# Two-layer modulated transformer with attention, dense feed-forward and mixture of experts

A Trainium2 kernel in raw Bass, and a series of changes to it. Each change is traced through the code, then its result is given.

The kernel runs two layers over 256 tokens held as two tiles of 128 partitions: each layer normalises, projects, attends and mixes, and then runs a dense feed-forward (first layer) or eight expert slots plus up to three overflow slots (second layer). SP streams weights into a ring of three buffers `W`; ACT rounds each part to a high half, DVE and Pool share the subtraction that gives the low half, and PE multiplies with the halves into the eight banks of `ps`. The parts have one running number, so `hi_done`, `lo_done`, `lop_done` and `parts_used` count them in the same order on every engine. The expert stage picks rows of `xn` for each slot, gathers them through `ps`, runs seven blocks per slot and adds the combined result to `x`. Apart from PE's own sequence of accumulating matmuls, order between engines and between dependent instructions of one engine comes from explicit semaphore waits.

## The inputs

The reference program's inputs, by name, type and shape:

~~~text
x: float32 [1, 256, 1024]
c: float32 [1, 1024]
positions: int32 [1, 256]
ada_w: float32 [2, 1024, 6144]
ada_b: float32 [2, 6144]
norm_mix_g: float32 [2, 1024]
norm_ffn_g: float32 [2, 1024]
w_in: float32 [2, 1024, 2304]
w_out: float32 [2, 1024, 1024]
sink: float32 [2, 8]
lam_q1: float32 [2, 64]
lam_k1: float32 [2, 64]
lam_q2: float32 [2, 64]
lam_k2: float32 [2, 64]
subln_g: float32 [2, 128]
ffn_w_gate: float32 [1, 1024, 3584]
ffn_w_up: float32 [1, 1024, 3584]
ffn_w_down: float32 [1, 3584, 1024]
router_w: float32 [1, 1024, 8]
moe_w_gate: float32 [1, 8, 1024, 3584]
moe_w_up: float32 [1, 8, 1024, 3584]
moe_w_down: float32 [1, 8, 3584, 1024]
final_g: float32 [1024]
~~~

## The kernel

This version passes the check below. Parts that the changes do not touch are left out, as marked.

~~~python
import math
from contextlib import ExitStack
import numpy as np
import concourse.bass as bass
from concourse import mybir
ALU = mybir.AluOpType
ACT = mybir.ActivationFunctionType
AX_X = mybir.AxisListType.X
F32 = mybir.dt.float32
F32R = mybir.dt.float32r
I32 = mybir.dt.int32
U32 = mybir.dt.uint32
P = 128
D = 1024
SEQ = 256
DEPTH = 2
NT = SEQ // P
KD = D // P
HEAD = 64
HALF = HEAD // 2
EPS = 1e-6
N_WIN = 8
N_DIFF = 4
WIN_WIDTH = 512
IN_COLS = 2304
D_FF = 3584
BLOCK = 512
NB = D_FF // BLOCK
HB = BLOCK // 2
N_EXP = 8
MAX_OVER = 3
N_SLOT = N_EXP + MAX_OVER
SCALE = HEAD ** -0.5
MASKED = -1e30
ROUNDER = 12582912.0
TWO_PI_PARTS = (6.28125, 0.0019350051879882812, 3.0199159819567e-07)
CH = 4096
PART = CH // 2
PARTS = 6
IN_CHUNKS = 5
OUT_CHUNKS = 2
ADA_CHUNKS = 12
RING = 3
ADA_FIRST = 4
ADA_LATER = [[(0, n) for n in range(ADA_FIRST, ADA_CHUNKS)] + [(1, n) for n in range(ADA_FIRST)],
             [(1, n) for n in range(ADA_FIRST, ADA_CHUNKS)]]
ADA_STEP = [0, 0, 1] + [2 * (i - 2) for i in range(3, ADA_CHUNKS)]
IN_PARTS, OUT_PARTS = 2 * IN_CHUNKS, 2 * OUT_CHUNKS
IN_BASE = [0, IN_PARTS + OUT_PARTS + NB * PARTS]
OUT_BASE = [b + IN_PARTS for b in IN_BASE]
FF_BASE = [b + OUT_PARTS for b in OUT_BASE]
UNITS = 16
ROPE_GROUPS = [[(0, 8, 0)], [(0, 2, 4), (256, 4, 6)], [(0, 8, 8)], [(0, 4, 12)], []]
V_GROUPS = [[], [(128, 128, 0)], [], [(256, 256, 128)], [(0, 256, 384)]]
QK_TILES = 14
def pair(i):
    return (i + 4) % 8
def tiles_of(n):
    return (1, 0) if n == 2 * DEPTH else (0, 1)
# ... lines 60 to 89 left out
def build(nc, x_in, c_in, positions, inv_freq, ada_w, ada_b, mix_g, ffn_g, w_in, w_out, sink,
# ... lines 91 to 93 left out
    with ExitStack() as ctx:
        top = [(nc.sbuf_base + 63) // 64 * 64]
        def region(nbytes):
            at = top[0]
            top[0] += (nbytes + 31) // 32 * 32
            return at
        def place(name, shape, dtype, at=None):
            words = int(np.prod(shape[1:]))
            size = words * 4
            return nc.alloc_sbuf_tensor_at(name, shape, dtype, offset=region(size) if at is None else at)
        W = place("weights", [P, RING, CH], F32)
# ... lines 105 to 111 left out
        x = place("x", [P, NT, D], F32)
        xn = place("xn", [P, NT, D], F32)
        hTh = place("hT_hi", [P, KD, SEQ], F32R)
        hTl = place("hT_lo", [P, KD, SEQ], F32R)
        at = region(3 * 512 * 4)
        modrow = place("modrow", [P, 3, 512], F32, at)
        ysb = place("ysb", [P, D], F32, at)
        gate = place("gate", [P, 2, D], F32)
        fing = place("fing", [P, D], F32)
        at = at_work = region(17 * 1024)
        v = place("v", [P, NT, 640], F32, at)
        scores = place("scores", [P, 2, 2, SEQ], F32, at + 5120)
        rope_a = place("rope_a", [P, 512], F32, at + 5120)
        rope_b = place("rope_b", [P, 512], F32, at + 5120 + 2048)
        E = place("E", [P, 2, 2, SEQ], F32, at + 9216)
        tmp = place("tmp", [P, 2, 512], F32, at + 9216)
        PT = place("PT", [P, 2, 4, P], F32, at + 13312)
# ... lines 129 to 164 left out
        A = place("A", [P, DEPTH, 2, KD], F32)
# ... lines 166 to 195 left out
        rank = place("rank", [P, N_EXP + 1], F32)
        sel = place("sel", [P, MAX_OVER, N_EXP], F32)
        prod = place("prod", [P, 5, N_EXP], F32)
        posr = place("posr", [P, NT], F32)
        tabf = place("tabf", [P, 2, 4], F32)
        table = place("table", [P, 2, 4], I32)
        done_mark = place("done_mark", [P, 1 + NT], F32)
        assert top[0] <= nc.sbuf_usable_end, top[0]
        ps = ctx.enter_context(nc.psum_tensor("ps", [P, 8, 512], F32))
        def sem(name):
            return ctx.enter_context(nc.semaphore(name))
        w_loaded = [sem(f"w_loaded{i}") for i in range(RING)]
        rows_loaded, x_loaded, consts_loaded, late_loaded = sem("rows_loaded"), sem("x_loaded"), sem("consts_loaded"), sem("late_loaded")
# ... lines 209 to 225 left out
        x_ffn, tile_ps = sem("x_ffn"), sem("tile_ps")
        rw_hi, rw_lo, logit_ps, logits_copied = (
            sem("rw_hi"), sem("rw_lo"), sem("logit_ps"), sem("logits_copied"))
        gap_ready, gap_exp, chosen_ready, pos_ps, routed = (
            sem("gap_ready"), sem("gap_exp"), sem("chosen_ready"), sem("pos_ps"), sem("routed"))
        pick_ready, gather_ps, xs_ready = sem("pick_ready"), sem("gather_ps"), sem("xs_ready")
        slot_hi, slot_lo, pickw_ready = sem("slot_hi"), sem("slot_lo"), sem("pickw_ready")
        pickT_ps, pickT_ready, y_ready = sem("pickT_ps"), sem("pickT_ready"), sem("y_ready")
        comb_ps, x_added, moe_done = sem("comb_ps"), sem("x_added"), sem("moe_done")
        dve_step, out_ready, out_written = sem("dve_step"), sem("out_ready"), sem("out_written")
        def bias_loads(layer, rounds):
            src = ada_b[layer].rearrange("(r g n) -> g r n", r=3, g=4)
            return [(modrow[32 * g:32 * g + 32, rounds, :], src[g][rounds].partition_broadcast(32))
                    for g in range(4)]
        row_loads = [
# ... lines 241 to 251 left out
        CONSTS = 16 * len(const_loads)
        SETUP = 9
# ... lines 254 to 258 left out
                    u.rearrange("e (k p) (j n) -> e j p k n", p=P, n=BLOCK),
                    d.rearrange("e (j k p) n -> e j p k n", p=P, k=BLOCK // P))
        dense_v, moe_v = ff_views(w_gate, w_up, w_down), ff_views(moe_gate[0], moe_up[0], moe_down[0])
        hg_ff = [t[:].rearrange("p c (k g n) -> p c k g n", k=4, g=2) for t in (Hg, Lg)]
        hd_ff = [t[:].rearrange("p (k n) -> p k n", n=D) for t in (Hd, Ld)]
        def split_views(hslot, off, n, pool):
            a, b = (off + n * 11 // 16, off + n) if pool else (off, off + n * 11 // 16)
            return slice(a, b)
        def halves(hslot):
            return (Hg[:, hslot, :], Lg[:, hslot, :]) if hslot < 2 else (Hd[:], Ld[:])
        def straight_parts(kind, layer, c):
            base = IN_BASE[layer] + 2 * c + (IN_PARTS if kind == "out" else 0)
            n = PART if kind == "out" or c < IN_CHUNKS - 1 else PART // 2
            i = c + (IN_CHUNKS if kind == "out" else 0)
            hslot = 2 if (kind, c) == ("out", 1) else i % 2
            for h in range(2):
                if hslot == 2:
                    freed = 0
                elif i >= 2:
                    freed = base + h - 3
                elif layer:
                    freed = FF_BASE[0] + PARTS * (NB - 1) + 2 * i + h + 1
                else:
                    freed = 0
                yield base + h, plan[(kind, layer, c)][0], hslot, h * n, n, freed
        block = ctx.enter_context(nc.Block())
        NEW_KINDS = [[(0, (0, 2))], [(0, (2, 6)), (1, (0, 2))], [(1, (2, 6))]]
# ... lines 286 to 288 left out
        def _(sp):
# ... lines 290 to 318 left out
            def mixer(layer):
# ... lines 320 to 322 left out
                columns_out(layer, 1)
            def blocks(views, e, base, first):
                gate_v, up_v, down_v = views
                with sp.Fori(0, NB) as j:
                    for c in range(2):
                        value = (first + j) * PARTS + (base - PARTS + 2 * c + 2)
                        sp.wait_ge(hi_done, value)
                        sp.wait_ge(lo_done, value)
                        sp.wait_ge(lop_done, value)
                        dst = W[:, c, :].rearrange("p (k g n) -> p k g n", k=4, g=2)
                        for g, view in enumerate((gate_v, up_v)):
                            src = view[bass.ds(e, 1), bass.ds(j, 1), :, 4 * c:4 * c + 4, :]
                            sp.dma_start(dst[:, :, g, :], src.rearrange("a b p k n -> p (a b k) n")).then_inc(
                                w_loaded[c], 16)
                    value = (first + j) * PARTS + base
                    sp.wait_ge(hi_done, value)
                    sp.wait_ge(lo_done, value)
                    sp.wait_ge(lop_done, value)
                    src = down_v[bass.ds(e, 1), bass.ds(j, 1), :, :, :]
                    sp.dma_start(W[:, 2, :].rearrange("p (k n) -> p k n", n=D),
                                 src.rearrange("a b p k n -> p (a b k) n")).then_inc(w_loaded[2], 16)
# ... lines 344 to 359 left out
            for i, t in enumerate(tiles_of(2 * DEPTH)):
                sp.wait_ge(out_ready, i + 1)
                sp.dma_start(out[0, t * P:t * P + P, :], xn[:, t, :]).then_inc(out_written, 16)
            sp.wait_ge(out_written, 16 * NT)
        @block.gpsimd
        def _(pool):
            pool.memset(ident[:], 0.0).then_inc(setup_done, 1)
            pool.memset(mask[:], 0.0).then_inc(setup_done, 1)
            pool.memset(ones[:], 1.0).then_inc(setup_done, 1)
            pool.memset(half_neg[:], -0.5).then_inc(setup_done, 1)
            pool.wait_ge(setup_done, 4)
            pool.affine_select(out=ident[:], in_=ident[:], compare_op=ALU.not_equal, fill=1.0, base=0,
                               pattern=[[-1, P]], channel_multiplier=1).then_inc(setup_done, 1)
# ... lines 373 to 378 left out
            pool.iota(iota_row[:], pattern=[[1, P]], base=0, channel_multiplier=0,
                      allow_small_or_imprecise_dtypes=True).then_inc(setup_done, 1)
            def low(q, wslot, hslot, off, n):
                at = split_views(hslot, off, n, True)
                hi, lo = halves(hslot)
                pool.wait_ge(hi_done, q + 1)
                pool.tensor_tensor(lo[:, at], W[:, wslot, at], hi[:, at].bitcast(F32),
                                   ALU.subtract).then_inc(lop_done, 1)
            def straight(kind, layer, c):
                for q, wslot, hslot, off, n, _ in straight_parts(kind, layer, c):
                    low(q, wslot, hslot, off, n)
            def low_part(base, b, i):
                low(b * PARTS + (base + i), i // 2, i // 2, (i % 2) * PART, PART)
            def blocks(base, first):
                with pool.Fori(0, NB - 1) as j:
                    for i in range(4, PARTS):
                        low_part(base, first + j, i)
                    for i in range(4):
                        low_part(base, first + (j + 1), i)
                for i in range(4, PARTS):
                    low_part(base, first + (NB - 1), i)
# ... lines 400 to 402 left out
            def norm(n):
                for i, t in enumerate(tiles_of(n)):
                    pool.wait_ge(ms_done, NT * n + i + 1)
                    pool.tensor_tensor(rstd[:, t:t + 1], ms[:, t:t + 1], half_neg[:, 0:1], ALU.pow).then_inc(
                        rstd_done, 1)
            for layer in range(DEPTH):
                if layer:
                    straight("in", layer, 0)
                norm(2 * layer)
                for c in range(1 if layer else 0, IN_CHUNKS):
                    straight("in", layer, c)
                straight("out", layer, 0)
                for t in range(NT):
                    pool.wait_ge(dms_done, NT * layer + t + 1)
                    four = slice(N_DIFF * t, N_DIFF * t + N_DIFF)
                    pool.tensor_tensor(rstd_d[:, four], ms_d[:, four], half_neg[:, four],
                                       ALU.pow).then_inc(drstd_done, 1)
                straight("out", layer, 1)
# ... lines 421 to 427 left out
            blocks(FF_BASE[1], (N_EXP - 1) * NB)
            pool.wait_ge(table_ready, 1)
            with pool.Fori(0, MAX_OVER) as o:
                used = pool.value_load(table[0:1, 1, bass.ds(o, 1)], min_val=0, max_val=1)
# ... lines 432 to 436 left out
        def _(act):
# ... lines 438 to 446 left out
            act.activation(vecrows[0:KD, :], vecrows[0:KD, :], ACT.Silu).then_inc(vec_silu, 1)
            def high(q, wslot, hslot, off, n, loaded, freed):
                act.wait_ge(w_loaded[wslot], loaded)
                if not isinstance(freed, int) or freed > 0:
                    act.wait_ge(parts_used, freed)
                act.activation(halves(hslot)[0][:, off:off + n], W[:, wslot, off:off + n],
                               ACT.Copy).then_inc(hi_done, 1)
            def straight(kind, layer, c):
                for q, wslot, hslot, off, n, freed in straight_parts(kind, layer, c):
                    high(q, wslot, hslot, off, n, plan[(kind, layer, c)][2], freed)
            def square(n):
                done, first, step = ((x_loaded, 16 * NT, 0), (x_mixed, 3, 1), (x_ffn, 2, 2), (x_mixed, 7, 1),
                                     (moe_done, 1, 1))[n]
                for i, t in enumerate(tiles_of(n)):
                    act.wait_ge(done, first + i * step)
                    act.activation(xn[:, t, :], x[:, t, :], ACT.Square,
                                   accum_out=ssq[:, t:t + 1]).then_inc(sq_done, 1)
            def split_transposed(n):
                for kk in range(KD // 2):
                    act.wait_ge(tr_copied, 4 * n + kk + 1)
                    act.activation(hTh[:, 2 * kk:2 * kk + 2, :],
                                   tmp[:, kk % 2, :].rearrange("p (k n) -> p k n", k=2),
                                   ACT.Copy).then_inc(tr_hi, 1)
# ... lines 470 to 507 left out
            def high_part(base, loads, b, i):
                per = 32 if i < 4 else 16
                high(None, i // 2, i // 2, (i % 2) * PART, PART,
                     b * per + (loads[i // 2] + per), b * PARTS + (base + i - 5))
            def blocks(base, first, loads, nu, split=True, follows=False, ahead=None, mid=None, last=None):
                part = lambda b, i: high_part(base, loads, b, i)
                def silu(b, i):
# ... lines 515 to 519 left out
                def turned(b, i):
                    act.wait_ge(at_ps, b * nu + (U0[nu] + i + 1))
                    act.activation(aTh[:, i % 2, :, :],
                                   ps[:, 6 + i % 2, 0:2 * P].rearrange("p (k n) -> p k n", k=2),
                                   ACT.Copy).then_inc(at_hi, 1)
                def one(b, is_first, is_last):
                    whole = is_first and not split
                    more = follows or not is_last
# ... lines 528 to 566 left out
            def gathered(n):
                act.wait_ge(gather_ps, n)
                for k in range(KD):
                    a = act.activation(xsT[:, k, :], ps[:, 2 + k // 4, (k % 4) * P:(k % 4) * P + P], ACT.Identity,
# ... lines 571 to 573 left out
            def input_high():
                act.activation(hTh[:, :, 0:P], xsT[:], ACT.Copy).then_inc(slot_hi, 1)
            def slot(s, split, follows):
                def turned_rows():
                    act.wait_ge(pickT_ps, s + 1)
                    act.activation(pickT[:], ps[:, 2, 0:NT * P].rearrange("p (t n) -> p t n", t=NT),
                                   ACT.Copy).then_inc(pickT_ready, 1)
                    act.wait_ge(slot_lo, s + 1)
                blocks(FF_BASE[1], s * NB, plan["experts"], 2, split, follows,
                       turned_rows, lambda: gathered(s + 2), input_high)
            square(0)
            act.wait_ge(arg_ready, 1)
            act.activation(cosF[:, :, 0, :], arg[:, 1], ACT.Sin).then_inc(sin_done, 1)
            act.activation(cosF[:, :, 1, :], arg[:, 1], ACT.Sin).then_inc(sin_done, 1)
            act.activation(sinS[:, :, 1, :], arg[:, 0], ACT.Sin).then_inc(sin_done, 1)
            act.wait_ge(lam_dot, 1)
            act.activation(lame[:], lams[:], ACT.Exp).then_inc(lam_exp, 1)
            for layer in range(DEPTH):
                straight("in", layer, 0)
                if layer:
                    square(2 * layer)
                split_transposed(3 * layer)
                for c in range(1, IN_CHUNKS):
                    straight("in", layer, c)
                straight("out", layer, 0)
                if not layer:
                    act.wait_ge(cols_ps, 1)
                    for dst, src in bias_loads(1, slice(0, 1)):
                        act.dma_start(dst, src).then_inc(bias_loaded, 16)
                attention(layer)
                split_transposed(3 * layer + 1)
                gates(layer)
                if not layer:
                    act.wait_ge(late_loaded, 32)
                    act.activation(rwh[:], rw[:], ACT.Copy).then_inc(rw_hi, 1)
                    act.wait_ge(cols_ps, 2)
                    for dst, src in bias_loads(1, slice(1, 3)):
                        act.dma_start(dst, src).then_inc(bias_loaded, 16)
                straight("out", layer, 1)
                act.wait_ge(parts_used, OUT_BASE[layer])
                for i in range(4):
                    high_part(FF_BASE[layer], plan["experts" if layer else "dense"], 0, i)
                square(2 * layer + 1)
                split_transposed(3 * layer + 2)
                if not layer:
                    blocks(FF_BASE[0], 0, plan["dense"], 4)
                else:
# ... lines 621 to 635 left out
        def _(dve):
            step = Count(dve_step)
            def then(instruction):
                dve.wait_ge(dve_step, step.mark(instruction))
            def low(q, wslot, hslot, off, n):
                at = split_views(hslot, off, n, False)
                hi, lo = halves(hslot)
                dve.wait_ge(hi_done, q + 1)
                dve.tensor_tensor(lo[:, at], W[:, wslot, at], hi[:, at].bitcast(F32),
                                  ALU.subtract).then_inc(lo_done, 1)
            def straight(kind, layer, c):
                for q, wslot, hslot, off, n, _ in straight_parts(kind, layer, c):
                    low(q, wslot, hslot, off, n)
            def setup():
                dve.wait_ge(consts_loaded, CONSTS)
                then(dve.tensor_copy(pos_f[:], pos_i[:]))
                for t in range(NT):
                    i = dve.tensor_scalar(ang[:, t, :], inv[:], pos_f[:, t:t + 1], None, ALU.mult)
                then(i)
                for which, quarter in ((0, 0.0), (1, 0.25)):
                    then(dve.tensor_scalar(turns[:], ang[:], 1.0 / (2 * math.pi), quarter, ALU.mult, ALU.add))
                    then(dve.tensor_scalar(turns[:], turns[:], ROUNDER, None, ALU.add))
                    then(dve.tensor_scalar(turns[:], turns[:], -ROUNDER, None, ALU.add))
                    src = ang[:]
                    for part in TWO_PI_PARTS:
                        then(dve.scalar_tensor_tensor(out=arg[:, which], in0=turns[:], scalar=-part, in1=src,
                                                      op0=ALU.mult, op1=ALU.add))
                        src = arg[:, which]
                    then(dve.tensor_scalar(arg[:, which], src, quarter * 2 * math.pi, None, ALU.add))
                    i = dve.tensor_scalar(arg[:, which], src, 3.1415925, -3.1415925, ALU.min, ALU.max)
                    if which:
                        i.then_inc(arg_ready, 1)
                    else:
                        then(i)
                for i in range(2):
                    then(dve.tensor_tensor(lamv[:, 2 * i, :], lamv[:, 2 * i, :], lamv[:, 2 * i + 1, :], ALU.mult))
                    last = dve.reduce_sum(lams[:, i, :], lamv[:, 2 * i, :].rearrange("p (l n) -> p l n", l=DEPTH), AX_X)
                last.then_inc(lam_dot, 1)
                dve.wait_ge(lam_exp, 1)
                then(dve.tensor_tensor(neglam[:], lame[:, 1, :], lame[:, 0, :], ALU.subtract))
                for layer in range(DEPTH):
                    start = 0.8 - 0.6 * math.exp(-0.3 * layer)
                    dve.tensor_scalar(neglam[:, layer:layer + 1], neglam[:, layer:layer + 1], -start, None, ALU.add)
                    dve.tensor_scalar(subgs[:, layer, :], subg[:, layer, :], 1.0 - start, None, ALU.mult)
                dve.tensor_scalar(negsink[:], sinks[:], -1.0, None, ALU.mult)
                dve.wait_ge(sin_done, 3)
                then(dve.tensor_scalar(sinS[:, :, 0, :], sinS[:, :, 1, :], -1.0, None, ALU.mult))
# ... lines 683 to 686 left out
            def mod_round(layer, r):
                dve.wait_ge(ada_used, ADA_CHUNKS * layer + 4 * r + 4)
                dve.wait_ge(bias_loaded, 64 * (1 + layer + (1 if layer and r else 0)))
                dve.tensor_tensor(modrow[:, r, :], ps[:, 2, :], modrow[:, r, :], ALU.add).then_inc(mod_ready, 1)
            def mod_columns(n):
                dve.wait_ge(cols_ps, n + 1)
                for layer, (a, b) in NEW_KINDS[n]:
                    i = dve.tensor_copy(modc[:, layer, a:b], ps[:, 0, KD * a:KD * b].rearrange(
                        "p (a k) -> p a k", a=b - a))
                then(i)
                for layer, (a, b) in NEW_KINDS[n]:
                    f = 0 if a == 0 else 1
                    g = KD * (1 + 2 * f + layer)
                    i = dve.scalar_tensor_tensor(out=A[:, layer, f, :], in0=modc[:, layer, 3 * f + 1, :], scalar=1.0,
                                                 in1=vcols[:, g:g + KD], op0=ALU.add, op1=ALU.mult)
                i.then_inc(cols_ready, 1)
                dve.wait_ge(cols_ready, n + 1)
            def normalise(n):
                for i, t in enumerate(tiles_of(n)):
                    dve.wait_ge(sq_done, NT * n + i + 1)
                    dve.tensor_scalar(ms[:, t:t + 1], ssq[:, t:t + 1], 1.0 / D, EPS, ALU.mult,
                                      ALU.add).then_inc(ms_done, 1)
                for i, t in enumerate(tiles_of(n)):
                    dve.wait_ge(rstd_done, NT * n + i + 1)
                    if n < 4:
                        dve.tensor_scalar(xn[:, t, :], x[:, t, :], rstd[:, t:t + 1], None, ALU.mult).then_inc(xn_done, 1)
                    else:
                        dve.scalar_tensor_tensor(out=xn[:, t, :], in0=x[:, t, :], scalar=rstd[:, t:t + 1],
                                                 in1=fing[:], op0=ALU.mult, op1=ALU.mult).then_inc(out_ready, 1)
            def split_transposed(n, f):
                for kk in range(KD // 2 + 1):
                    if kk < KD // 2:
                        dve.wait_ge(tr_ps, 4 * n + kk + 1)
                        if kk >= 2:
                            dve.wait_ge(tr_hi, 4 * n + kk - 1)
                            dve.wait_ge(tr_lo, 4 * n + kk - 1)
                        if f is None:
                            i = dve.tensor_copy(tmp[:, kk % 2, :], ps[:, 2 + kk % 2, :])
                        else:
                            for h in range(2):
                                k = 2 * kk + h
                                i = dve.tensor_scalar(tmp[:, kk % 2, h * SEQ:h * SEQ + SEQ],
                                                      ps[:, 2 + kk % 2, h * SEQ:h * SEQ + SEQ],
                                                      A[:, n // 3, f, k:k + 1], modc[:, n // 3, 3 * f, k:k + 1],
                                                      ALU.mult, ALU.add)
                        i.then_inc(tr_copied, 1)
                    if kk:
                        kp = kk - 1
                        dve.wait_ge(tr_hi, 4 * n + kp + 1)
                        dve.tensor_tensor(hTl[:, 2 * kp:2 * kp + 2, :],
                                          tmp[:, kp % 2, :].rearrange("p (k n) -> p k n", k=2),
                                          hTh[:, 2 * kp:2 * kp + 2, :].bitcast(F32), ALU.subtract).then_inc(tr_lo, 1)
            def rope(layer, c, t):
                if t == 0:
                    dve.wait_ge(proj_ps, IN_CHUNKS * layer + c + 1)
                else:
                    dve.wait_ge(parts_used, IN_BASE[layer] + 2 * c + 2)
# ... lines 744 to 845 left out
            def mixed(layer):
                low_part(FF_BASE[layer], 0, 0)
                low_part(FF_BASE[layer], 0, 1)
                for c in range(OUT_CHUNKS):
# ... lines 850 to 857 left out
                    if c == 0:
                        low_part(FF_BASE[layer], 0, 2)
                        low_part(FF_BASE[layer], 0, 3)
            def low_part(base, b, i):
                low(b * PARTS + (base + i), i // 2, i // 2, (i % 2) * PART, PART)
            def blocks(base, first, nu, split=True, follows=False, summed=None, earlier=None, later=None,
                       ahead=None):
                part = lambda b, i: low_part(base, b, i)
                def gated(b, i):
                    dve.wait_ge(silu_done, b * nu + (U0[nu] + i + 1))
                    dve.tensor_tensor(act_sb[:, i % 2, :], sg[:, i % 2, :], ps[:, 4 + i % 2, HB:2 * HB],
                                      ALU.mult).then_inc(act_done, 1)
                def turned(b, i):
                    dve.wait_ge(at_hi, b * nu + (U0[nu] + i + 1))
                    dve.tensor_tensor(aTl[:, i % 2, :, :],
                                      ps[:, 6 + i % 2, 0:2 * P].rearrange("p (k n) -> p k n", k=2),
                                      aTh[:, i % 2, :, :].bitcast(F32), ALU.subtract).then_inc(at_lo, 1)
                def one(b, is_first, is_last):
                    whole = is_first and not split
                    more = follows or not is_last
                    if whole:
                        for i in range(4):
                            part(b, i)
                        gated(b, 0)
                        if earlier:
                            earlier()
                        part(b, 4)
                    else:
                        part(b, 4)
                        if is_first and earlier:
                            earlier()
                        part(b, 5)
                        gated(b, 0)
                    for i in range(1, nu - 1):
                        turned(b, i - 1)
                        gated(b, i)
                    turned(b, nu - 2)
                    if whole:
                        part(b, 5)
                    if more:
                        part(b + 1, 0)
# ... lines 899 to 904 left out
                    if is_first and later:
                        later()
                    if is_last and ahead:
                        ahead()
                    if more:
                        part(b + 1, 2)
                        part(b + 1, 3)
                one(first + 0, True, False)
                with dve.Fori(0, NB - 2) as j:
                    one(first + (j + 1), False, False)
                one(first + (NB - 1), False, True)
            def dense_out():
                for t in range(NT):
                    if t == 0:
                        dve.wait_ge(tile_ps, 1)
                    else:
                        dve.wait_ge(parts_used, FF_BASE[0] + NB * PARTS)
                    for h in range(2):
                        cols = slice(512 * h, 512 * h + 512)
                        then(dve.tensor_tensor(tmp[:, h, :], ps[:, 2 * t + h, :], gate[:, 1, cols], ALU.mult))
                        dve.tensor_tensor(x[:, t, cols], x[:, t, cols], tmp[:, h, :], ALU.add).then_inc(x_ffn, 1)
# ... lines 926 to 933 left out
            def route():
# ... lines 935 to 965 left out
                then(dve.tensor_scalar(posS[:, :, 0:N_EXP], wtmp[:], -1.0, None, ALU.add))
                picks(pick, 0, False).then_inc(pick_ready, 1)
                then(dve.tensor_scalar(over[:], ps[:, 5, 2 * N_EXP:3 * N_EXP], float(P), None, ALU.is_gt))
                then(dve.memset(rank[:, 0:1], 0.0))
# ... lines 970 to 989 left out
            def input_low():
                dve.tensor_tensor(hTl[:, :, 0:P], xsT[:], hTh[:, :, 0:P].bitcast(F32),
                                  ALU.subtract).then_inc(slot_lo, 1)
            def gated_output(n):
                dve.wait_ge(parts_used, n * (NB * PARTS) + FF_BASE[1])
                for h in range(2):
                    i = dve.tensor_tensor(ysb[:, 512 * h:512 * h + 512], ps[:, h, :],
                                          gate[:, 1, 512 * h:512 * h + 512], ALU.mult)
                i.then_inc(y_ready, 1)
            def add_to_x(n, marks=False):
                for i in range(4):
                    t, cols = 1 - i // 2, slice(512 * (i % 2), 512 * (i % 2) + 512)
                    dve.wait_ge(comb_ps, n * 4 + (i - 3))
                    dve.wait_ge(x_added, n * 4)
                    dve.tensor_tensor(x[:, t, cols], x[:, t, cols], ps[:, i, :], ALU.add).then_inc(x_added, 1)
                    if marks and i % 2:
                        dve.memset(done_mark[:, t + 1:t + 2], 0.0).then_inc(moe_done, 1)
            def slot(s, first, split, follows):
                def next_rows():
                    dve.wait_ge(gather_ps, s + 1)
                    picks(pick, s + 1, False).then_inc(pick_ready, 1)
                    picks(pickw, s, True).then_inc(pickw_ready, 1)
                def next_input():
                    dve.wait_ge(slot_hi, s + 2)
                    input_low()
                blocks(FF_BASE[1], s * NB, 2, split, follows,
                       summed=None if first else lambda: add_to_x(s),
                       earlier=None if first else lambda: gated_output(s),
                       later=next_rows, ahead=next_input)
            columns()
            dve.wait_ge(x_loaded, 16 * NT)
            normalise(0)
            setup()
            for layer in range(DEPTH):
                first = [part[:-1] for part in straight_parts("in", layer, 0)]
                if not layer:
                    mod_round(0, 0)
                    mod_columns(0)
                else:
                    dense_out()
                    normalise(2 * layer)
                low(*first[0])
                split_transposed(3 * layer, 0)
                low(*first[1])
                straight("in", layer, 1)
                for c in range(IN_CHUNKS):
                    for t in range(NT):
                        rope(layer, c, t)
                    if c + 2 < IN_CHUNKS:
                        straight("in", layer, c + 2)
                    elif c + 2 == IN_CHUNKS:
                        straight("out", layer, 0)
                attention(layer)
                split_transposed(3 * layer + 1, None)
                mod_columns(layer + 1)
                straight("out", layer, 1)
                dve.wait_ge(gates_ready, 4 * layer + 4)
                mixed(layer)
                dve.wait_ge(x_mixed, 4 * layer + 4)
                normalise(2 * layer + 1)
                split_transposed(3 * layer + 2, 1)
                if not layer:
                    dve.wait_ge(rw_hi, 1)
                    dve.tensor_tensor(rwl[:], rw[:], rwh[:].bitcast(F32), ALU.subtract).then_inc(rw_lo, 1)
                    blocks(FF_BASE[0], 0, 4)
                else:
                    route()
            dve.memset(done_mark[:, 0:1], 0.0).then_inc(x_added, 4)
            dve.wait_ge(slot_hi, 1)
            input_low()
            slot(0, True, True, True)
            with dve.Fori(0, N_EXP - 2) as s:
                slot(s + 1, False, True, True)
            slot(N_EXP - 1, False, True, False)
            dve.wait_ge(table_ready, 1)
            with dve.Fori(0, MAX_OVER) as o:
# ... lines 1066 to 1074 left out
        def _(pe):
# ... lines 1076 to 1087 left out
                mm.then_inc(ada_used, 1)
            def mod_columns(n):
                rounds = ((0,), (1, 2, 0), (1, 2))[n]
                pe.wait_ge(mod_ready, (1, 4, 6)[n])
                for r in rounds:
                    for i in range(4):
                        mm = pe.matmul(ps[:, 0, 16 * r + i:16 * r + i + 13:4], modrow[:, r, i * P:i * P + P],
                                       ident[:, 0:P:32], start=True, stop=True)
                mm.then_inc(cols_ps, 1)
            def gates(layer):
                for i, chunk in enumerate((4, 5, 10, 11)):
                    g, r = chunk % 4, chunk // 4
                    pe.matmul(ps[:, 4 + i, :], ones[32 * g:32 * g + 1, :], modrow[32 * g:32 * g + 1, r, :],
                              start=True, stop=True).then_inc(gates_ps, 1)
# ... lines 1102 to 1119 left out
            def project(kind, layer, c, split=None):
# ... lines 1121 to 1123 left out
                for t in range(NT):
                    if kind == "in":
                        i = 2 * c + t
                        if i >= 2:
                            pe.wait_ge(rope_done, 2 * IN_CHUNKS * layer + i - 1)
                        bank = i % 2
                    else:
# ... lines 1131 to 1143 left out
            def attention(layer):
                pe.wait_ge(rope_done, 2 * IN_CHUNKS * (layer + 1))
                for m in range(QK_TILES // 2):
                    if m >= 2:
# ... lines 1148 to 1156 left out
                for i in range(UNITS + 3):
# ... lines 1158 to 1191 left out
                    for k, (of, n) in enumerate(ADA_LATER[layer]):
                        if ADA_STEP[k] == i:
                            ada_chunk(of, n)
            def gate_up(i, nu, ks, base, b, is_first):
                half, t = (i // 2, i % 2) if nu == 4 else (i, 0)
                tok = slice(t * P, t * P + P)
# ... lines 1198 to 1210 left out
            def turn(i, nu, b):
# ... lines 1212 to 1214 left out
                mm.then_inc(at_ps, 1)
            def down(i, nu, ns, base, b, is_first, is_last=False):
                half, t = (i // 2, i % 2) if nu == 4 else (i, 0)
                if 0 in ns:
# ... lines 1219 to 1222 left out
                for n in ns:
                    k = 2 * half + n
                    for h in range(2):
                        cols = slice(512 * h, 512 * h + 512)
                        mm = three(ps[:, 2 * t + h, :], aTh[:, i % 2, n, :], aTl[:, i % 2, n, :],
                                   hd_ff[0][:, k, cols], hd_ff[1][:, k, cols], is_first and k == 0, False)
                if i == nu - 1 or (i == nu - 2 and ns == ((1,) if nu == 2 else (0,))):
                    mm.then_inc(parts_used, 1)
                elif is_last and i == nu - 2:
                    mm.then_inc(tile_ps, 1)
            def blocks(base, first, nu, summed=None, rows=None, gathering=None):
                def one(b, is_first, is_last):
                    if is_last and rows:
                        rows()
                    gate_up(0, nu, range(KD), base, b, is_first)
                    if is_last and gathering:
                        gathering()
                    for i in range(1, nu):
                        gate_up(i, nu, range(0, KD // 2), base, b, is_first)
                        turn(i - 1, nu, b)
                        gate_up(i, nu, range(KD // 2, KD), base, b, is_first)
                        if i < nu - 1:
                            down(i - 1, nu, (0, 1), base, b, is_first)
                    if is_first and summed:
                        summed()
                    down(nu - 2, nu, (0,), base, b, is_first)
                    turn(nu - 1, nu, b)
                    down(nu - 2, nu, (1,), base, b, is_first, is_last)
                    down(nu - 1, nu, (0, 1), base, b, is_first)
                one(first + 0, True, False)
                with pe.Fori(0, NB - 2) as j:
                    one(first + (j + 1), False, False)
                one(first + (NB - 1), False, True)
            def route():
                pe.wait_ge(rw_lo, 1)
                for k in range(KD):
                    if k % 2 == 0:
                        pe.wait_ge(tr_lo, 4 * 5 + k // 2 + 1)
                    for i, (w, a) in enumerate(((rwh, hTh), (rwl, hTh), (rwh, hTl), (rwl, hTl))):
                        mm = pe.matmul(ps[0:N_EXP, 4, 0:SEQ], w[:, k, :], a[:, k, :],
                                       start=(k == 0 and i == 0), stop=(k == KD - 1 and i == 3))
                mm.then_inc(logit_ps, 1)
                pe.wait_ge(logits_copied, 1)
                for t in range(NT):
                    mm = pe.transpose(ps[:, 6, t * N_EXP:t * N_EXP + N_EXP], lgT[:, t * P:t * P + P],
                                      ident[0:N_EXP, 0:N_EXP])
                mm.then_inc(logit_ps, 1)
                pe.wait_ge(chosen_ready, 1)
                at = [slice(i * N_EXP, i * N_EXP + N_EXP) for i in range(3)]
                pe.matmul(ps[:, 5, at[0]], before[:], chosen[:, 0, :], start=True, stop=True)
                for i, first in ((1, ones), (2, ones)):
                    pe.matmul(ps[:, 5, at[i]], first[:], chosen[:, 0, :], start=True, stop=False)
                    mm = pe.matmul(ps[:, 5, at[i]], (before if i == 1 else ones)[:], chosen[:, 1, :],
                                   start=False, stop=True)
                mm.then_inc(pos_ps, 1)
            def gather(n):
                pe.wait_ge(pick_ready, n)
                for k in range(KD):
                    for t in range(NT):
                        mm = pe.matmul(ps[:, 2 + k // 4, (k % 4) * P:(k % 4) * P + P], xn[:, t, k * P:k * P + P],
                                       pick[:, t, :], start=(t == 0), stop=(t == NT - 1))
                mm.then_inc(gather_ps, 1)
            def combine(n):
                pe.wait_ge(pickT_ready, n)
# ... lines 1287 to 1291 left out
            def slot(s, follows):
                def summed():
                    combine(s)
                    pe.wait_ge(x_added, s * 4 + 2)
                def rows():
                    pe.wait_ge(pickw_ready, s + 1)
                    pe.wait_ge(x_added, s * 4 + 4)
                    for t in range(NT):
                        mm = pe.transpose(ps[:, 2, t * P:t * P + P], pickw[:, t, :], ident[:])
                    mm.then_inc(pickT_ps, 1)
                def gathering():
                    pe.wait_ge(pickT_ready, s + 1)
                    gather(s + 2)
                pe.wait_ge(slot_lo, s + 1)
                blocks(FF_BASE[1], s * NB, 2, summed if follows else None, rows, gathering)
            pe.wait_ge(setup_done, SETUP)
            pe.wait_ge(vec_silu, 1)
            pe.transpose(ps[:, 3, 0:40], vecrows[:], ident[0:40, 0:40]).then_inc(vec_ps, 1)
            pe.wait_ge(vec_cols, 1)
            for layer in range(DEPTH):
                if not layer:
# ... lines 1313 to 1347 left out
_INS = ["x", "c", "positions", "inv_freq", "ada_w", "ada_b", "norm_mix_g", "norm_ffn_g", "w_in", "w_out",
        "sink", "lam_q1", "lam_k1", "lam_q2", "lam_k2", "subln_g", "ffn_w_gate", "ffn_w_up", "ffn_w_down",
        "router_w", "moe_w_gate", "moe_w_up", "moe_w_down", "final_g"]
def kernel(**inputs):
# ... lines 1352 to 1357 left out
    for name in _INS:
        a = np.ascontiguousarray(data[name])
        arrays[f"in_{name}_dram"] = a
        args.append(nc.dram_tensor(f"in_{name}_dram", a.shape, mybir.dt.from_np(a.dtype), kind="ExternalInput").ap())
    out = nc.dram_tensor("out_0_dram", (1, SEQ, D), F32, kind="ExternalOutput").ap()
# ... lines 1363 to 1366 left out
~~~

## The check

Each version is built for the chip and then run in the instruction-level simulator with its race detector on. The run must end, and the outputs must be finite and agree with the reference within bounds. A version can fail by a data race (a PSUM bank conflict among them), a semaphore race, a deadlock, NaN or inf, wrong values, a read of memory that it has not written, or a refusal by the build. The simulator fills memory that was never written with NaN and refuses most reads of bytes that still belong to an earlier tile.

## Change 1, to the kernel above

~~~diff
--- before.py
+++ after.py
@@ -1054,7 +1054,7 @@
                     blocks(FF_BASE[0], 0, 4)
                 else:
                     route()
-            dve.memset(done_mark[:, 0:1], 0.0).then_inc(x_added, 4)
+            dve.memset(done_mark[:], 0.0).then_inc(x_added, 4)
             dve.wait_ge(slot_hi, 1)
             input_low()
             slot(0, True, True, True)
@@ -1091,7 +1091,7 @@
                 pe.wait_ge(mod_ready, (1, 4, 6)[n])
                 for r in rounds:
                     for i in range(4):
-                        mm = pe.matmul(ps[:, 0, 16 * r + i:16 * r + i + 13:4], modrow[:, r, i * P:i * P + P],
+                        mm = pe.matmul(ps[:, 3, 16 * r + i:16 * r + i + 13:4], modrow[:, r, i * P:i * P + P],
                                        ident[:, 0:P:32], start=True, stop=True)
                 mm.then_inc(cols_ps, 1)
             def gates(layer):
~~~

The DVE memset that raises x_added by 4 now covers all of done_mark, and the PE matmuls of mod_columns write bank 3 of ps instead of bank 0. Two things are to be checked: whether the whole-buffer memset of done_mark is ordered before the later memsets of its columns in add_to_x, and whether the DVE mod_columns reads the ps bank that those matmuls write.

`dve.memset(done_mark[:], 0.0).then_inc(x_added, 4)` writes three columns. The printed lines raise `x_added` by this memset and by the additions in `add_to_x`. The slots call `add_to_x(s)` for s of 1 or more, and each addition there stands behind `dve.wait_ge(x_added, n * 4)`. The first call must see 4 before it has added anything, and only the memset supplies that. The column memsets come behind this wait, so this place is ordered.

For `mod_columns(0)` PE takes r = 0 and i = 0 to 3. The slices `16 * r + i:16 * r + i + 13:4` fill columns 0 to 15 of bank 3, and `cols_ps` becomes 1. DVE waits for that count and copies `ps[:, 0, KD * a:KD * b]` with a = 0 and b = 2, which is columns 0 to 15 of bank 0.

The projection uses `bank = i % 2`, but it needs `hTh`, and DVE starts `split_transposed(3 * layer, 0)` only after `mod_columns(0)`. The copy therefore reads `ps` where nothing has been written, and a chip would take stale words into `modc`.

Verdict: it reads memory that it has not written, or goes out of bounds.

Result: the version read memory that it had not written, or went out of bounds.

~~~text
RuntimeError: Attempt to read data for psum tensor ps (id: 1) accessed memory that's uninitialized
~~~

## Change 2, to the kernel above

This one passes the check and is taken as given; a later change starts from it.

~~~diff
--- before.py
+++ after.py
@@ -116,7 +116,9 @@
         at = region(3 * 512 * 4)
         modrow = place("modrow", [P, 3, 512], F32, at)
         ysb = place("ysb", [P, D], F32, at)
-        gate = place("gate", [P, 2, D], F32)
+        at = region(2 * D * 4)
+        gate = place("gate", [P, 2, D], F32, at)
+        xs_rows = place("xs_rows", [P, D], F32, at)
         fing = place("fing", [P, D], F32)
         at = at_work = region(17 * 1024)
         v = place("v", [P, NT, 640], F32, at)
@@ -199,7 +201,7 @@
         posr = place("posr", [P, NT], F32)
         tabf = place("tabf", [P, 2, 4], F32)
         table = place("table", [P, 2, 4], I32)
-        done_mark = place("done_mark", [P, 1 + NT], F32)
+        done_mark = place("done_mark", [P, 2 + NT], F32)
         assert top[0] <= nc.sbuf_usable_end, top[0]
         ps = ctx.enter_context(nc.psum_tensor("ps", [P, 8, 512], F32))
         def sem(name):
@@ -229,6 +231,7 @@
         gap_ready, gap_exp, chosen_ready, pos_ps, routed = (
             sem("gap_ready"), sem("gap_exp"), sem("chosen_ready"), sem("pos_ps"), sem("routed"))
         pick_ready, gather_ps, xs_ready = sem("pick_ready"), sem("gather_ps"), sem("xs_ready")
+        rows_ps, rows_copied = sem("rows_ps"), sem("rows_copied")
         slot_hi, slot_lo, pickw_ready = sem("slot_hi"), sem("slot_lo"), sem("pickw_ready")
         pickT_ps, pickT_ready, y_ready = sem("pickT_ps"), sem("pickT_ready"), sem("y_ready")
         comb_ps, x_added, moe_done = sem("comb_ps"), sem("x_added"), sem("moe_done")
@@ -861,7 +864,7 @@
             def low_part(base, b, i):
                 low(b * PARTS + (base + i), i // 2, i // 2, (i % 2) * PART, PART)
             def blocks(base, first, nu, split=True, follows=False, summed=None, earlier=None, later=None,
-                       ahead=None):
+                       spread=None, ahead=None):
                 part = lambda b, i: low_part(base, b, i)
                 def gated(b, i):
                     dve.wait_ge(silu_done, b * nu + (U0[nu] + i + 1))
~~~

## Change 3, to the kernel above

~~~diff
--- before.py
+++ after.py
@@ -199,7 +199,7 @@
         posr = place("posr", [P, NT], F32)
         tabf = place("tabf", [P, 2, 4], F32)
         table = place("table", [P, 2, 4], I32)
-        done_mark = place("done_mark", [P, 1 + NT], F32)
+        done_mark = place("done_mark", [P, 1], F32)
         assert top[0] <= nc.sbuf_usable_end, top[0]
         ps = ctx.enter_context(nc.psum_tensor("ps", [P, 8, 512], F32))
         def sem(name):
@@ -262,7 +262,7 @@
         hg_ff = [t[:].rearrange("p c (k g n) -> p c k g n", k=4, g=2) for t in (Hg, Lg)]
         hd_ff = [t[:].rearrange("p (k n) -> p k n", n=D) for t in (Hd, Ld)]
         def split_views(hslot, off, n, pool):
-            a, b = (off + n * 11 // 16, off + n) if pool else (off, off + n * 11 // 16)
+            a, b = (off + n * 3 // 4, off + n) if pool else (off, off + n * 3 // 4)
             return slice(a, b)
         def halves(hslot):
             return (Hg[:, hslot, :], Lg[:, hslot, :]) if hslot < 2 else (Hd[:], Ld[:])
@@ -407,9 +407,10 @@
                         rstd_done, 1)
             for layer in range(DEPTH):
                 if layer:
-                    straight("in", layer, 0)
+                    for c in range(2):
+                        straight("in", layer, c)
                 norm(2 * layer)
-                for c in range(1 if layer else 0, IN_CHUNKS):
+                for c in range(0 if not layer else 2, IN_CHUNKS):
                     straight("in", layer, c)
                 straight("out", layer, 0)
                 for t in range(NT):
@@ -589,11 +590,12 @@
             act.wait_ge(lam_dot, 1)
             act.activation(lame[:], lams[:], ACT.Exp).then_inc(lam_exp, 1)
             for layer in range(DEPTH):
-                straight("in", layer, 0)
                 if layer:
+                    for c in range(2):
+                        straight("in", layer, c)
                     square(2 * layer)
                 split_transposed(3 * layer)
-                for c in range(1, IN_CHUNKS):
+                for c in range(0 if not layer else 2, IN_CHUNKS):
                     straight("in", layer, c)
                 straight("out", layer, 0)
                 if not layer:
@@ -1003,7 +1005,8 @@
                     dve.wait_ge(x_added, n * 4)
                     dve.tensor_tensor(x[:, t, cols], x[:, t, cols], ps[:, i, :], ALU.add).then_inc(x_added, 1)
                     if marks and i % 2:
-                        dve.memset(done_mark[:, t + 1:t + 2], 0.0).then_inc(moe_done, 1)
+                        then(dve.memset(done_mark[:], 0.0))
+                        dve.memset(done_mark[:], 0.0).then_inc(moe_done, 1)
             def slot(s, first, split, follows):
                 def next_rows():
                     dve.wait_ge(gather_ps, s + 1)
@@ -1021,17 +1024,18 @@
             normalise(0)
             setup()
             for layer in range(DEPTH):
-                first = [part[:-1] for part in straight_parts("in", layer, 0)]
                 if not layer:
                     mod_round(0, 0)
                     mod_columns(0)
                 else:
+                    for c in range(2):
+                        straight("in", layer, c)
                     dense_out()
                     normalise(2 * layer)
-                low(*first[0])
                 split_transposed(3 * layer, 0)
-                low(*first[1])
-                straight("in", layer, 1)
+                if not layer:
+                    for c in range(2):
+                        straight("in", layer, c)
                 for c in range(IN_CHUNKS):
                     for t in range(NT):
                         rope(layer, c, t)
@@ -1054,7 +1058,7 @@
                     blocks(FF_BASE[0], 0, 4)
                 else:
                     route()
-            dve.memset(done_mark[:, 0:1], 0.0).then_inc(x_added, 4)
+            dve.memset(done_mark[:], 0.0).then_inc(x_added, 4)
             dve.wait_ge(slot_hi, 1)
             input_low()
             slot(0, True, True, True)
~~~

The change shrinks done_mark to one column written twice per tile, moves the DVE/Pool split to three quarters, and regroups the first two input chunks on three engines. Two things are to be checked: whether the regrouped straight calls leave every wait on hi_done, parts_used and ms_done satisfiable, and whether all memsets of done_mark in add_to_x are ordered against one another.

`straight_parts` numbers the first two chunks of layer 1 as parts 56 to 59, and ACT, DVE and Pool each still take chunks in rising order, so `hi_done` of `q + 1` keeps its meaning. ACT's `freed` values there are 51 to 54, below the 56 that ends the dense stage, and they precede the wait of `square(2)` for `x_ffn`. DVE does its two chunks, then `dense_out` and `normalise(2)`, which raises the `ms_done` that Pool's `norm(2)` awaits after the same chunks. The chain runs one way, so these waits are met.

In `add_to_x` tile 1 is marked at i = 1 and tile 0 at i = 3. The second memset at i = 1 raises only `moe_done`, for which ACT's `square` waits. DVE then waits for `comb_ps` and for `x_added` of `n * 4`, already met at i = 0. Neither counts that memset. At i = 3 the next memset writes the same single column, and its `then` waits only afterwards.

Two unordered writes of `done_mark` are a race. Both store 0.0, so a chip would hold the same bytes either way.

Verdict: it fails with a data race.

Result: the version failed with a data race.

~~~text
RaceCondition: Single-core race (core 0)
WRITE(done_mark_144) without proper synchronization with prior op WRITE(done_mark_144) which is DVE instruction #1435, but this WRITE is only synchronized with DVE instructions through #1434.
Prior Instruction I-4217 : DVE Memset wait:S[dve_step]>=213 out=[dt.float32@done_mark_144_set:[[1, 128], [1, 1]]] mode=Const constant=0  update:S[moe_done]++1
Current Instruction I-4226 : DVE Memset out=[dt.float32@done_mark_144_set:[[1, 128], [1, 1]]] mode=Const constant=0  update:S[dve_step]++1
~~~

## Change 4, to the kernel above

~~~diff
--- before.py
+++ after.py
@@ -262,7 +262,7 @@
         hg_ff = [t[:].rearrange("p c (k g n) -> p c k g n", k=4, g=2) for t in (Hg, Lg)]
         hd_ff = [t[:].rearrange("p (k n) -> p k n", n=D) for t in (Hd, Ld)]
         def split_views(hslot, off, n, pool):
-            a, b = (off + n * 11 // 16, off + n) if pool else (off, off + n * 11 // 16)
+            a, b = (off + n * 3 // 4, off + n) if pool else (off, off + n * 3 // 4)
             return slice(a, b)
         def halves(hslot):
             return (Hg[:, hslot, :], Lg[:, hslot, :]) if hslot < 2 else (Hd[:], Ld[:])
@@ -407,9 +407,10 @@
                         rstd_done, 1)
             for layer in range(DEPTH):
                 if layer:
-                    straight("in", layer, 0)
+                    for c in range(2):
+                        straight("in", layer, c)
                 norm(2 * layer)
-                for c in range(1 if layer else 0, IN_CHUNKS):
+                for c in range(0 if not layer else 2, IN_CHUNKS):
                     straight("in", layer, c)
                 straight("out", layer, 0)
                 for t in range(NT):
@@ -589,11 +590,12 @@
             act.wait_ge(lam_dot, 1)
             act.activation(lame[:], lams[:], ACT.Exp).then_inc(lam_exp, 1)
             for layer in range(DEPTH):
-                straight("in", layer, 0)
                 if layer:
+                    for c in range(2):
+                        straight("in", layer, c)
                     square(2 * layer)
                 split_transposed(3 * layer)
-                for c in range(1, IN_CHUNKS):
+                for c in range(0 if not layer else 2, IN_CHUNKS):
                     straight("in", layer, c)
                 straight("out", layer, 0)
                 if not layer:
@@ -1021,17 +1023,18 @@
             normalise(0)
             setup()
             for layer in range(DEPTH):
-                first = [part[:-1] for part in straight_parts("in", layer, 0)]
                 if not layer:
                     mod_round(0, 0)
                     mod_columns(0)
                 else:
+                    for c in range(2):
+                        straight("in", layer, c)
                     dense_out()
                     normalise(2 * layer)
-                low(*first[0])
                 split_transposed(3 * layer, 0)
-                low(*first[1])
-                straight("in", layer, 1)
+                if not layer:
+                    for c in range(2):
+                        straight("in", layer, c)
                 for c in range(IN_CHUNKS):
                     for t in range(NT):
                         rope(layer, c, t)
@@ -1054,7 +1057,7 @@
                     blocks(FF_BASE[0], 0, 4)
                 else:
                     route()
-            dve.memset(done_mark[:, 0:1], 0.0).then_inc(x_added, 4)
+            dve.memset(done_mark[:], 0.0).then_inc(x_added, 4)
             dve.wait_ge(slot_hi, 1)
             input_low()
             slot(0, True, True, True)
~~~

The change moves the DVE/Pool split to three quarters, regroups the first two input chunks on ACT, Pool and DVE, and lets the x_added memset cover all of done_mark. Two things are to be checked: whether that memset is ordered before the done_mark column memsets in add_to_x, and whether the three engines' new orders of straight, normalise and norm leave no cycle of waits.

The memset over all of `done_mark` raises `x_added` by 4, and the additions in `add_to_x` raise it by one each. Slots pass `add_to_x(s)` only when s is 1 or more, and each addition of a call stands behind `dve.wait_ge(x_added, n * 4)`. At the first call nothing has been added, so the 4 it needs is the memset's. The column memsets stand behind that wait on DVE and are ordered.

In layer 0 DVE and ACT both run `split_transposed` before their weight parts. Its waits are on `tr_ps`, `tr_copied`, `tr_hi` and `tr_lo`, none of which needs a weight part. ACT then takes parts 0 to 3 with `freed` 0. Both branches of `split_views` share the boundary `off + n * 3 // 4`, so the two shares stay disjoint and complete.

In layer 1 ACT's parts 56 to 59 wait for `parts_used` of 51 to 54, inside the dense stage that ends at 56. They come before `square(2)`, so `hi_done` reaches 60 without `x_ffn`. DVE and Pool finish their shares; `dense_out` raises `x_ffn`; ACT squares; `normalise(2)` raises `ms_done`; Pool's `norm(2)` raises `rstd_done`; DVE writes `xn`. Each step waits only for steps before it, for dense blocks that need none of them, or for loads, so there is no cycle.

Verdict: it passes the check.

Result: the version passed the check.

## Change 5, on top of change 4

~~~diff
--- before.py
+++ after.py
@@ -1005,7 +1005,8 @@
                     dve.wait_ge(x_added, n * 4)
                     dve.tensor_tensor(x[:, t, cols], x[:, t, cols], ps[:, i, :], ALU.add).then_inc(x_added, 1)
                     if marks and i % 2:
-                        dve.memset(done_mark[:, t + 1:t + 2], 0.0).then_inc(moe_done, 1)
+                        then(dve.memset(done_mark[:], 0.0))
+                        dve.memset(done_mark[:], 0.0).then_inc(moe_done, 1)
             def slot(s, first, split, follows):
                 def next_rows():
                     dve.wait_ge(gather_ps, s + 1)
~~~

In add_to_x, each marked tile now gets two memsets of the whole of done_mark, the first waited for through dve_step and the second raising moe_done, instead of one memset of its own column. Two things are to be checked: whether the second tile's first memset is ordered after the first tile's last one, and whether moe_done still rises only after the tile's additions to x.

With marks, `add_to_x` marks tile 1 at i = 1 and tile 0 at i = 3. At i = 1 the first memset covers three columns and `then` waits for it through `dve_step`. The second covers the same columns and raises `moe_done`, which ACT's `square` waits for. DVE then goes through i = 2 and i = 3, waiting for `comb_ps` and for `x_added` of `n * 4`, a count already met at i = 0. The second memset contributes to neither. At i = 3 `then(dve.memset(done_mark[:], 0.0))` issues its write first and waits afterwards. The Trainium skill, on its page "VectorE: DVE Perf Modes", says that the drain between Vector ops is no visibility fence, so queue order does not stand in for a wait.

For `moe_done`, each tile's additions precede the first memset, and the second is issued once `dve_step` has counted the first. The rise stays behind the additions.

The second tile's first memset thus overlaps, unordered, the first tile's last write of `done_mark`: a race. Both store 0.0, so a chip would be left with the same bytes.

Verdict: it fails with a data race.

Result: the version failed with a data race.

~~~text
RaceCondition: Single-core race (core 0)
WRITE(done_mark_144) without proper synchronization with prior op WRITE(done_mark_144) which is DVE instruction #1435, but this WRITE is only synchronized with DVE instructions through #1434.
Prior Instruction I-4217 : DVE Memset wait:S[dve_step]>=213 out=[dt.float32@done_mark_144_set:[[3, 128], [1, 3]]] mode=Const constant=0  update:S[moe_done]++1
Current Instruction I-4226 : DVE Memset out=[dt.float32@done_mark_144_set:[[3, 128], [1, 3]]] mode=Const constant=0  update:S[dve_step]++1
~~~

## Change 6, on top of change 4

~~~diff
--- before.py
+++ after.py
@@ -407,10 +407,9 @@
                         rstd_done, 1)
             for layer in range(DEPTH):
                 if layer:
-                    for c in range(2):
-                        straight("in", layer, c)
+                    straight("in", layer, 0)
                 norm(2 * layer)
-                for c in range(0 if not layer else 2, IN_CHUNKS):
+                for c in range(1 if layer else 0, IN_CHUNKS):
                     straight("in", layer, c)
                 straight("out", layer, 0)
                 for t in range(NT):
@@ -1023,6 +1022,7 @@
             normalise(0)
             setup()
             for layer in range(DEPTH):
+                first = [part[:-1] for part in straight_parts("in", layer, 0)]
                 if not layer:
                     mod_round(0, 0)
                     mod_columns(0)
@@ -1057,7 +1057,7 @@
                     blocks(FF_BASE[0], 0, 4)
                 else:
                     route()
-            dve.memset(done_mark[:], 0.0).then_inc(x_added, 4)
+            dve.memset(done_mark[:, 0:1], 0.0).then_inc(x_added, 4)
             dve.wait_ge(slot_hi, 1)
             input_low()
             slot(0, True, True, True)
~~~

Pool again handles only input chunk 0 before norm in the second layer, DVE gains an unused list first, and the x_added memset covers one column of done_mark. Two things are to be checked: whether Pool's order, differing from that of ACT and DVE, leaves no cycle through hi_done, ms_done and rstd_done, and whether each lop_done count still stands for the part its waiters expect.

In layer 1 Pool does parts 56 and 57, and then `norm(2)` waits for `ms_done` of 5 and 6. DVE raises those in `normalise(2)`, behind its own chunks 0 and 1 and `dense_out`. The DVE chunks wait for `hi_done` of 57 to 60, and ACT gives all four after `parts_used` of 51 to 54, ahead of `square(2)` and its `x_ffn` wait. `dense_out` waits for `tile_ps` and for `parts_used` of 56. Nothing on this path waits for Pool's parts 58 and 59. So DVE reaches `ms_done`, Pool raises `rstd_done` to 5 and 6, DVE writes `xn`, and Pool goes on to chunk 1, whose `hi_done` counts are already there.

Pool raises `lop_done` once per `low`, and its chunks still run 0, 1, 2, 3, 4. `norm` raises `rstd_done` instead. After part q the count is therefore still q + 1: 58 before `norm(2)`, 60 after chunk 1.

The list `first` only evaluates Python tuples and issues no instruction. The narrower memset takes column 0 of `done_mark`, while `add_to_x` writes columns 1 and 2.

Verdict: it passes the check.

Result: the version passed the check.

## Change 7, on top of change 2

~~~diff
--- before.py
+++ after.py
@@ -49,6 +49,7 @@
 IN_BASE = [0, IN_PARTS + OUT_PARTS + NB * PARTS]
 OUT_BASE = [b + IN_PARTS for b in IN_BASE]
 FF_BASE = [b + OUT_PARTS for b in OUT_BASE]
+SPREAD = 4
 UNITS = 16
 ROPE_GROUPS = [[(0, 8, 0)], [(0, 2, 4), (256, 4, 6)], [(0, 8, 8)], [(0, 4, 12)], []]
 V_GROUPS = [[], [(128, 128, 0)], [], [(256, 256, 128)], [(0, 256, 384)]]
@@ -875,7 +876,7 @@
                     dve.tensor_tensor(aTl[:, i % 2, :, :],
                                       ps[:, 6 + i % 2, 0:2 * P].rearrange("p (k n) -> p k n", k=2),
                                       aTh[:, i % 2, :, :].bitcast(F32), ALU.subtract).then_inc(at_lo, 1)
-                def one(b, is_first, is_last):
+                def one(b, is_first, is_last, j=None):
                     whole = is_first and not split
                     more = follows or not is_last
                     if whole:
@@ -891,6 +892,8 @@
                             earlier()
                         part(b, 5)
                         gated(b, 0)
+                        if spread and j is not None:
+                            spread(j)
                     for i in range(1, nu - 1):
                         turned(b, i - 1)
                         gated(b, i)
@@ -913,8 +916,10 @@
                         part(b + 1, 2)
                         part(b + 1, 3)
                 one(first + 0, True, False)
-                with dve.Fori(0, NB - 2) as j:
-                    one(first + (j + 1), False, False)
+                with dve.Fori(0, SPREAD) as j:
+                    one(first + (j + 1), False, False, j)
+                for n in range(SPREAD + 1, NB - 1):
+                    one(first + n, False, False)
                 one(first + (NB - 1), False, True)
             def dense_out():
                 for t in range(NT):
@@ -1006,19 +1011,23 @@
                     dve.wait_ge(x_added, n * 4)
                     dve.tensor_tensor(x[:, t, cols], x[:, t, cols], ps[:, i, :], ALU.add).then_inc(x_added, 1)
                     if marks and i % 2:
-                        dve.memset(done_mark[:, t + 1:t + 2], 0.0).then_inc(moe_done, 1)
+                        dve.memset(done_mark[:, t + 2:t + 3], 0.0).then_inc(moe_done, 1)
             def slot(s, first, split, follows):
                 def next_rows():
                     dve.wait_ge(gather_ps, s + 1)
                     picks(pick, s + 1, False).then_inc(pick_ready, 1)
                     picks(pickw, s, True).then_inc(pickw_ready, 1)
+                def spread(j):
+                    dve.wait_ge(rows_ps, s * SPREAD + (j + 1))
+                    dve.tensor_copy(xs_rows[:, bass.ds(j * (D // SPREAD), D // SPREAD)],
+                                    ps[:, 2, 0:D // SPREAD]).then_inc(rows_copied, 1)
                 def next_input():
                     dve.wait_ge(slot_hi, s + 2)
                     input_low()
                 blocks(FF_BASE[1], s * NB, 2, split, follows,
                        summed=None if first else lambda: add_to_x(s),
                        earlier=None if first else lambda: gated_output(s),
-                       later=next_rows, ahead=next_input)
+                       later=next_rows, spread=spread, ahead=next_input)
             columns()
             dve.wait_ge(x_loaded, 16 * NT)
             normalise(0)
@@ -1058,6 +1067,7 @@
                 else:
                     route()
             dve.memset(done_mark[:, 0:1], 0.0).then_inc(x_added, 4)
+            dve.memset(done_mark[:, 1:2], 0.0).then_inc(rows_copied, 1)
             dve.wait_ge(slot_hi, 1)
             input_low()
             slot(0, True, True, True)
@@ -1233,11 +1243,13 @@
                     mm.then_inc(parts_used, 1)
                 elif is_last and i == nu - 2:
                     mm.then_inc(tile_ps, 1)
-            def blocks(base, first, nu, summed=None, rows=None, gathering=None):
-                def one(b, is_first, is_last):
+            def blocks(base, first, nu, summed=None, spread=None, rows=None, gathering=None):
+                def one(b, is_first, is_last, j=None):
                     if is_last and rows:
                         rows()
                     gate_up(0, nu, range(KD), base, b, is_first)
+                    if spread and j is not None:
+                        spread(j)
                     if is_last and gathering:
                         gathering()
                     for i in range(1, nu):
@@ -1253,8 +1265,10 @@
                     down(nu - 2, nu, (1,), base, b, is_first, is_last)
                     down(nu - 1, nu, (0, 1), base, b, is_first)
                 one(first + 0, True, False)
-                with pe.Fori(0, NB - 2) as j:
-                    one(first + (j + 1), False, False)
+                with pe.Fori(0, SPREAD) as j:
+                    one(first + (j + 1), False, False, j)
+                for n in range(SPREAD + 1, NB - 1):
+                    one(first + n, False, False)
                 one(first + (NB - 1), False, True)
             def route():
                 pe.wait_ge(rw_lo, 1)
@@ -1299,14 +1313,27 @@
                 def rows():
                     pe.wait_ge(pickw_ready, s + 1)
                     pe.wait_ge(x_added, s * 4 + 4)
+                    pe.wait_ge(rows_copied, s * SPREAD + (SPREAD + 1))
                     for t in range(NT):
                         mm = pe.transpose(ps[:, 2, t * P:t * P + P], pickw[:, t, :], ident[:])
                     mm.then_inc(pickT_ps, 1)
+                def spread(j):
+                    pe.wait_ge(pick_ready, s + 2)
+                    pe.wait_ge(x_added, s * 4 + 4)
+                    pe.wait_ge(rows_copied, s * SPREAD + (j + 1))
+                    for t in range(NT):
+                        mm = pe.matmul(ps[:, 2, 0:D // SPREAD], pick[:, t, :],
+                                       xn[:, t, bass.ds(j * (D // SPREAD), D // SPREAD)],
+                                       start=(t == 0), stop=(t == NT - 1))
+                    mm.then_inc(rows_ps, 1)
                 def gathering():
                     pe.wait_ge(pickT_ready, s + 1)
-                    gather(s + 2)
+                    for k in range(KD):
+                        mm = pe.transpose(ps[:, 2 + k // 4, (k % 4) * P:(k % 4) * P + P],
+                                          xs_rows[:, k * P:k * P + P], ident[:])
+                    mm.then_inc(gather_ps, 1)
                 pe.wait_ge(slot_lo, s + 1)
-                blocks(FF_BASE[1], s * NB, 2, summed if follows else None, rows, gathering)
+                blocks(FF_BASE[1], s * NB, 2, summed if follows else None, spread, rows, gathering)
             pe.wait_ge(setup_done, SETUP)
             pe.wait_ge(vec_silu, 1)
             pe.transpose(ps[:, 3, 0:40], vecrows[:], ident[0:40, 0:40]).then_inc(vec_ps, 1)
~~~

The expert gather is spread over four blocks: PE gathers row slices into ps bank 2, DVE copies them to xs_rows, and PE transposes xs_rows where gather(s + 2) ran. Two things are to be checked: whether the gate bytes under xs_rows are dead whenever it is written, and whether the rows_ps, rows_copied, pick_ready and x_added waits order every use of ps bank 2 without deadlock.

`xs_rows` is 4096 bytes, exactly `gate[:, 0, :]`. `dense_out` and `gated_output` read `gate[:, 1, ...]`, which begins where it ends. DVE writes `xs_rows` only in the slots, behind `mixed(1)` and the waits for `gates_ready` of 8 and `x_mixed` of 8, so the first row is dead.

In slot s, `x_added` of s*4 + 4 covers the readers of `ps[:, i, :]` in `add_to_x(s)`, and `pick_ready` of s + 2 covers `picks(pick, s + 1, False)`. The new memset starts `rows_copied` at 1, so trip j's wait for s*4 + j + 1 names the preceding copy; DVE's equal `rows_ps` value names this trip's matmul. `rows` waits for s*4 + 5, all four copies, before reusing bank 2. `gathering` waits for `pickT_ready`, ACT's read of that bank. The next slot's `slot_lo` follows ACT's gathered read, and DVE writes `xs_rows` again there after its `next_rows` has waited for the `gather_ps` of these transposes.

Both engines run blocks 0, 1 to 4, 5 and 6. PE's `spread` follows `gate_up(0, ...)` and needs only DVE work from earlier blocks; DVE awaits it before `turned`. The waits close no circle.

Verdict: it passes the check.

Result: the version passed the check.
